# A change to a kernel

A Trainium2 kernel in raw Bass. Each change is traced through the code before it is run; then its result is given, and at the end why.

## The inputs

From the reference program:

~~~python
D_MODEL = 1024
BATCH = 1
SEQ = 512
DEPTH = 1
CHUNK = 64
N_META = 16
Q_BLOCK = 128
HEAD_DIM = 64
ROPE_DIM = HEAD_DIM // 4
ROPE_THETA = 500000.0
SB_HEADS = 8
DSA_HEADS = 8
KV_LATENT = 128
NOPE_DIM = HEAD_DIM - ROPE_DIM
IDX_HEADS = 8
IDX_DIM = 64
TOPK_MAX = 256
N_GROUPS = 4
EXP_PER_GROUP = 8
N_EXPERTS = N_GROUPS * EXP_PER_GROUP
TOP_E = 2
D_EXPERT = 512
EXPERT_BLOCK = 128
NORM_EPS = 1e-6
SB_W = SB_HEADS * HEAD_DIM
DSA_W = DSA_HEADS * HEAD_DIM
SPLITS = (SB_W, SB_W, SB_W, DSA_W, KV_LATENT, ROPE_DIM, IDX_HEADS * IDX_DIM, IDX_DIM, IDX_HEADS, D_MODEL, D_MODEL)
IN_WIDTH = 3 * SB_W + DSA_W + KV_LATENT + ROPE_DIM + IDX_HEADS * IDX_DIM + IDX_DIM + IDX_HEADS + 2 * D_MODEL
D_MIX = D_MODEL
CONV_CH = D_MIX // 2
CONV_GROUPS = 8
CONV_K = 3
N_HEADS = 8
N_KV_HEADS = 2
ATTN_WIDTH = N_HEADS * HEAD_DIM
KV_WIDTH = N_KV_HEADS * HEAD_DIM
IN_WIDTH_2 = 3 * CONV_CH + ATTN_WIDTH + 2 * KV_WIDTH
WINDOW = 128
BLOCK = 128
N_BUCKETS = 32
MAX_DISTANCE = 128
def setup_inputs(seed=0):
    out = dict(first_inputs(seed))
    for name, value in second_inputs(seed + 1).items():
        if name != "x":
            out[name + "_2"] = value
    return out
def setup_inputs(seed=0):
    import zlib
    import numpy as np
    out = dict(_drawn_inputs(seed))
    spreads = {}
    factors = {'b_group': 2.943,
     'b_router': 2.982,
     'q_norm_g_2': 4.786,
     'k_norm_g_2': 4.656,
     'sinks_2': 200.0}
    for name, (base, spread) in spreads.items():
        noise = np.random.default_rng([zlib.crc32(name.encode()), seed]).standard_normal(out[name].shape)
        drawn = base * np.exp(spread * noise) if base else spread * noise
        out[name] = jnp.asarray(drawn.astype(out[name].dtype))
    for name, factor in factors.items():
        out[name] = (out[name] * factor).astype(out[name].dtype)
    return out
~~~

## The kernel

This version passes the check below. Parts that the changes do not touch are left out, as marked.

~~~python
import numpy as np
import concourse.bass as bass
from concourse import mybir
from concourse.alu_op_type import AluOpType as ALU
from contextlib import ExitStack
from functools import partial
F32 = mybir.dt.float32
F32R = mybir.dt.float32r
U32 = mybir.dt.uint32
I32 = mybir.dt.int32
ACT = mybir.ActivationFunctionType
AX = mybir.AxisListType.X
T = 512
# ... lines 14 to 16 left out
class Steps:
    def __init__(self, sem, by):
        self.sem, self.by, self.n, self.at, self.total = sem, by, 0, {}, None
    def __call__(self, *name):
        self.n += self.by
        if name:
            if self.total is None:
                assert name not in self.at, name
                self.at[name] = self.n
            else:
                assert self.at[name] == self.n, name
# ... lines 28 to 38 left out
    def then_inc(self, sem, value):
        return self
# ... lines 41 to 45 left out
    def wait_ge(self, sem, value):
        if value > self.seen.get(id(sem), 0):
            self.seen[id(sem)] = value
            if not self.counting:
                self.eng.wait_ge(sem, value)
# ... lines 51 to 86 left out
ARENA = 53200
# ... lines 88 to 90 left out
O_CST = 45184
O_WORK = 47360
C_ID, C_ONE, C_NEG, C_TRI, C_UP, C_TRIM, C_SEL, C_M8, C_BLK, C_IOTA, C_SWAP = (
    0, 128, 256, 384, 512, 640, 768, 1008, 1016, 1144, 1272)
C_N = 1400
V_MIX, V_FFN, V_FIN, V_N1, V_N2, V_BADA, V_COND, V_CONV, V_CG, V_AG, V_QG, V_KG = (
    0, 8, 16, 24, 32, 40, 88, 96, 108, 112, 116, 117)
V_N = 118
# ... lines 99 to 106 left out
        self.dv = counter(name + "_dve") if "dv" in has else None
        self.po = counter(name + "_pool") if "po" in has else None
# ... lines 109 to 113 left out
def build(nc, A, ctx):
    with nc.sbuf_tensor("arena", [128, ARENA], F32) as AR:
        pass
    PS = ctx.enter_context(nc.psum_tensor("psum", [128, 8, 512], F32))
# ... lines 118 to 134 left out
    def at(off, n):
        return AR[:, off:off + n]
# ... lines 137 to 143 left out
    CST = at(O_CST, C_N)
    VEC = at(O_CST + C_N, V_N)
    SMALL = O_CST + C_N + V_N
    assert SMALL <= O_WORK
    IDENT = CST[:, C_ID:C_ID + 128]
    ONE = CST[:, C_ONE:C_ONE + 128]
    NEG = CST[:, C_NEG:C_NEG + 128]
# ... lines 151 to 154 left out
    MOD = at(SMALL, 48)
    SC8 = at(SMALL + 140, 8)
    assert SMALL + 148 <= O_WORK
    OW = O_WORK
# ... lines 159 to 181 left out
    assert o <= O_XT, o
    SQ = at3(o_qi, 4, TK)
    RN = at(OW, TK)
    COS = at(OW + TK, TK)
    SIN = at(OW + 2 * TK, TK)
    T1 = at(OW + 3 * TK, TK)
    T2 = at(OW + 4 * TK, TK)
# ... lines 189 to 272 left out
    P = Stage(counter, "proj", "pe ac dv")
    UTR = [alias(2 * RING + 2112 * i, 2112) for i in range(3)] + [alias(o_kmb + 2048, 2112)]
    assert o_kmb + 2048 + 2112 <= O_XT
    WSP1 = [alias(o_qlat + 4 * T, 2048), alias(o_kmb, 2048), alias(OW + 6 * TK, 2048)]
# ... lines 277 to 279 left out
    UR = at3(OW + 3 * TK, 8, 128)
    VM = at(OW + 6 * TK + 2048, T)
    RI = at(2 * RING + 3 * 2112, T)
    RK = at(2 * RING + 3 * 2112 + T, TK)
    assert 2 * RING + 3 * 2112 + T + TK <= 4 * RING
# ... lines 285 to 481 left out
        for kt in range(4):
# ... lines 483 to 490 left out
    def proj_dv(dv):
# ... lines 492 to 509 left out
            if nb == 2:
                co, si, t1, t2, ou = (pair(x) for x in (co, si, t1, t2, ou))
            dv.tensor_tensor(t1, a, co, ALU.mult).then_inc(*P.dv())
            dv.tensor_tensor(t2, b, si, ALU.mult).then_inc(*P.dv(name, "read"))
            dv.wait_ge(*P.dv[name, "read"])
            dv.tensor_tensor(ou, t1, t2, ALU.add).then_inc(*P.dv(name))
        dv.wait_ge(*N1.dv["out", 7])
        for k in range(4):
            v = parts(UTR[k], 2)
            dv.wait_ge(*P.ac["ut", k])
            dv.tensor_tensor(v[:, 1], UT[:, 2 * k:2 * k + 2, :], v[:, 0].bitcast(F32), ALU.subtract).then_inc(*P.dv("ut", k))
        for j in range(4):
            ahead(j)
            if j % 2:
                dv.wait_ge(*P.pe["chunk", j])
                dv.tensor_copy(pair(KA[:, j, :]), PS[:, 2 * j:2 * j + 2, 0:264]).then_inc(*P.dv("ka", j))
        for j in range(4):
            ahead(4 + j)
            if j % 2:
                dv.wait_ge(*P.pe["chunk", 4 + j])
                dv.tensor_scalar(QA[:, j, :], PS[:, j, :], 0.125, None, ALU.mult).then_inc(*P.dv("qa", j))
        for j in (1, 3):
            dv.wait_ge(*P.pe["va", j])
            dv.tensor_copy(VA[:, j, :], PS[:, 4 + j, :]).then_inc(*P.dv("va", j))
        dv.tensor_copy(UR.rearrange("p k (r m) -> p k r m", r=8),
                       UT[:, :, 0:META].unsqueeze(2).to_broadcast([128, 8, 8, META])).then_inc(*P.dv("ur"))
        dv.wait_ge(*P.pe["vm"])
        dv.tensor_tensor(VM.rearrange("p (h d) -> p h d", h=8), PS[:, 0, :].rearrange("p (h d) -> p h d", h=8),
                         CST[:, C_M8:C_M8 + 8].unsqueeze(2).to_broadcast([128, 8, 64]), ALU.mult).then_inc(*P.dv("vm"))
        for j in range(4):
            ahead(8 + j)
            if j % 2:
                dv.wait_ge(*P.pe["chunk", 8 + j])
                dv.tensor_scalar(QBN[:, j, :], PS[:, 1 + j, :], 0.125, None, ALU.mult).then_inc(*P.dv("qbn", j))
        dv.wait_ge(*d_tab.end())
        ahead(13)
        rotate("rb", RB, PS[:, 1, :], 128, T, META, RB)
        ahead(14)
        rotate("kr", pair(KR), PS[:, 6:8, 0:264], 128, TK, 0, KR)
        ahead(15)
        dv.wait_ge(*d_zero.end())
        dv.wait_ge(*P.pe["ckv", 0])
        dv.tensor_copy(CKV[:, 0:4, :], PS[:, 0, :].rearrange("p (a b) -> p a b", a=4)).then_inc(*P.dv("ckv", 0))
        dv.wait_ge(*P.pe["ckv", 1])
        dv.tensor_copy(CKV[0:16, 4, :], PS[0:16, 1, 0:128]).then_inc(*P.dv("ckv", 1))
        ahead(16)
        rotate("rk", PS[0:16, 2:4, 0:264], PS[0:16, 4:6, 0:264], 16, TK, 0, RK)
        dv.wait_ge(*P.pe["wi"])
        dv.tensor_copy(WI, PS[:, 0, 0:32].rearrange("p (a b) -> p a b", a=4)).then_inc(*P.dv("wi"))
        ahead(17)
        rotate("ri", RI, PS[:, 7, :], 128, T, META, RI)
        for j in range(4):
            ahead(17 + j)
            if j % 2:
                dv.wait_ge(*P.pe["chunk", 17 + j])
                dv.tensor_copy(QI[:, j, :], PS[:, 3 + j, :]).then_inc(*P.dv("qi", j))
            if j == 1:
                dv.wait_ge(*N1.ac["cond"])
                sums(dv, 8)
                dv.wait_ge(*P.pe["chunk", 19])
                dv.tensor_copy(VM2, VM).then_inc(*P.dv("vm2"))
                for kt in range(4):
                    weights_dv(dv, 0, kt)
        dv.wait_ge(*S.ac["meta soft"])
        dv.scalar_tensor_tensor(PM, PS[:, 7, :], 0.0, EM, ALU.max, ALU.add).then_inc(*S.dv("meta"))
        for x in (1, 3, 5, 7):
            h = LATENT[x]
            dv.wait_ge(*P.pe["qlat", h if h > 3 else 3])
            dv.tensor_copy(QLAT[:, h, :], PS[:, 3 + x % 4, :]).then_inc(*P.dv("qlat", h))
        sums(dv, 7)
        wait_all(dv, P)
    def proj_po(po):
        po.wait_ge(*P.pe["chunk", 19])
        po.memset(KMB, 0.0).then_inc(*S.po("zero"))
        po.wait_ge(*S.po["zero"])
        for h in range(8):
            p0 = 64 * (h % 2)
            ins = po.tensor_copy(KMB[p0:p0 + 64, h // 2, 16 * h:16 * h + 16], KA[p0:p0 + 64, h // 2, 0:META])
        ins.then_inc(*S.po("kmb"))
        po.wait_ge(*S.po["kmb"])
# ... lines 590 to 595 stand in the diff
    OFF = [0, 512, 896, 1152]
    def by_tile(off):
        return [at(off + OFF[kt], NQ[kt]) for kt in range(4)]
# ... lines 599 to 604 stand in the diff
    def region(h, kt, a):
        i = h % 2
        return PS[:, 3 * i + 1, 0:128] if kt == 3 else PS[:, 3 * i + kt, a:T]
    PLACE = (1, 0, 2, 3)
    def ada_at(c):
        return at3(PLACE[c % 4] * RING, 8, 512)
    def scores_of(pe, h):
        j, p0 = h // 2, 64 * (h % 2)
        for kt in range(4):
            c = META + 128 * kt
            pe.matmul(region(h, kt, 128 * kt), KA[p0:p0 + 64, j, c:c + 128], QA[p0:p0 + 64, j, 128 * kt:T],
                      kt < 3, False).then_inc(*S.pe("z", h, kt))
    def stick_sp(sp):
        sp.wait_ge(*d_rot.end())
        fetch(sp, 3, 3 * RING, A["wada"][3], "wada", 3)
        for c in range(4, 12):
            sp.wait_ge(*S.pe["ada", c - 4])
            fetch(sp, PLACE[c % 4], PLACE[c % 4] * RING, A["wada"][c], "wada", c)
        wait_all(sp, P)
        for i in range(2):
            sp.wait_ge(*S.pe["ada", 9 - i])
            fetch(sp, i, i * RING, A["wp1"][6 + i], "gates", i)
        wait_all(sp, S)
    def stick_pe(pe):
        bank = [None] * 8
        def claim(*bs):
            for b in bs:
                if bank[b] is not None:
                    pe.wait_ge(*bank[b])
        def scores(h):
            i = h % 2
            claim(3 * i, 3 * i + 1, 3 * i + 2)
            scores_of(pe, h)
        for h in range(8):
            i, j, p0 = h % 2, h // 2, 64 * (h % 2)
            if h < 7:
                scores(h + 1)
# ... lines 642 to 656 stand in the diff
                for c in range(c0, c1):
                    pe.wait_ge(*S.dv["ada", c])
                    for k in range(4):
                        ins = pe.matmul(PS[:, 3 * i + 2, 4 * (c - c0) + k:4 * (c - c0) + k + 1],
                                        ada_at(c)[:, 0, 128 * k:128 * k + 128], ONE[:, 0:1], False, True)
                    ins.then_inc(*S.pe("ada", c))
                bank[3 * i + 2] = S.dv["mod", h]
            if h % 2 == 0:
                claim(6)
            for kt in range(4):
                pe.wait_ge(*S.po["a", h, kt])
                ins = pe.matmul(PS[p0:p0 + 64, 6, 128 * kt:T], VA[:, kt, 64 * h:64 * h + 64], EX[i][kt], kt == 0, kt == 3)
            ins.then_inc(*S.pe("y", h))
            if h % 2 == 1:
                bank[6] = S.dv["ya", j]
        pe.wait_ge(*S.ac["meta a"])
        for j in range(4):
            claim(j)
            pe.matmul(PS[:, j, :], VM2[:, 128 * j:128 * j + 128], PM, True, True).then_inc(*S.pe("meta y", j))
        wait_all(pe, S)
    def softplus(ac, z, e, *name):
        ac.activation(e, z, ACT.Abs).then_inc(*S.ac())
        ac.wait_ge(*S.ac.now())
        ac.activation(e, e, ACT.Exp, scale=-1.0).then_inc(*S.ac())
        ac.wait_ge(*S.ac.now())
        ac.activation(e, e, ACT.Ln, bias=1.0).then_inc(*S.ac(*name))
    def weights_ac(ac, h, kt):
        if h == 1 and kt == 0:
            ac.wait_ge(*S.dv["meta"])
        if h > 1 and kt == 0:
            ac.wait_ge(*S.pe["y", h - 2])
            ac.wait_ge(*S.pe["sel", h - 2])
        ac.wait_ge(*S.pe["z", h, 3 if kt == 1 else kt])
        if kt == 3:
            ac.wait_ge(*S.dv["keep", h, 1])
        softplus(ac, region(h, kt, 128 * kt), EX[h % 2][kt], "soft", h, kt)
    def stick_ac(ac):
        for h in range(8):
            for m, kt in enumerate((3, 2, 1, 0)):
                if h < 7:
                    weights_ac(ac, h + 1, m)
                ac.wait_ge(*S.pe["later", h, kt])
                for x in AFTER[kt]:
                    ac.activation(EX[h % 2][x], region(h, x, 128 * x), ACT.Exp).then_inc(*S.ac("a", h, x))
        ac.wait_ge(*S.pe["sel", 7])
        ac.activation(PM, PS[:, 7, :], ACT.Exp).then_inc(*S.ac("meta a"))
        wait_all(ac, S)
    step = [0]
    def sums(dv, count):
        for _ in range(count):
            c, k = step[0] // 8, step[0] % 8
            if c == 12:
                return
            step[0] += 1
            w = ada_at(c)
            if k == 0:
                dv.wait_ge(*ring[PLACE[c % 4]]["wada", c])
                dv.tensor_scalar(w[:, 0, :], w[:, 0, :], SC8[:, 0:1], None, ALU.mult).then_inc(*S.dv("ada", c, 0))
            else:
                dv.wait_ge(*S.dv["ada", c, k - 1])
                dv.scalar_tensor_tensor(w[:, 0, :], w[:, k, :], SC8[:, k:k + 1], w[:, 0, :], ALU.mult, ALU.add).then_inc(
                    *(S.dv("ada", c, k) if k < 7 else S.dv("ada", c)))
    def weights_dv(dv, h, kt):
        if h > 1 and kt == 0:
            dv.wait_ge(*S.pe["y", h - 2])
            dv.wait_ge(*S.pe["sel", h - 2])
        dv.wait_ge(*S.ac["soft", h, kt])
        dv.scalar_tensor_tensor(PT[h % 2][kt], region(h, kt, 128 * kt), 0.0, EX[h % 2][kt], ALU.max, ALU.add).then_inc(
            *S.dv("keep", h, kt))
    def stick_dv(dv):
        for h in range(8):
            if h < 7:
                for kt in range(4):
                    weights_dv(dv, h + 1, kt)
                    sums(dv, 3)
                c0, c1 = ada_done(h - 1) if h else 0, ada_done(h)
                dv.wait_ge(*S.pe["ada", c1 - 1])
                dv.tensor_tensor(MOD[:, 4 * c0:4 * c1], PS[:, 3 * (h % 2) + 2, 0:4 * (c1 - c0)],
                                 VEC[:, V_BADA + 4 * c0:V_BADA + 4 * c1], ALU.add).then_inc(*S.dv("mod", h))
            if h % 2 == 1:
                dv.wait_ge(*S.pe["y", h])
                dv.tensor_copy(YA[:, h // 2, :], PS[:, 6, :]).then_inc(*S.dv("ya", h // 2))
        for j in range(4):
            dv.wait_ge(*S.pe["meta y", j])
            dv.wait_ge(*S.dv["ya", j])
            dv.tensor_tensor(YA[:, j, :], YA[:, j, :], PS[:, j, :], ALU.add).then_inc(*S.dv("y", j))
        wait_all(dv, S)
# ... lines 744 to 749 stand in the diff
                if made == "a":
                    po.wait_ge(*S.ac["a", h, x])
                    strict(po, EX[h % 2][x][:, 0:128], "a", h, x)
# ... lines 753 to 758 stand in the diff
    YB = QI
    o_va = O_TEMP + 8 * TK + 4 * TK + 4 * T
    RS = [at(o_va + TK * i, TK) for i in range(2)]
    QM = at3(o_va + 2 * TK, 4, 128)
    PB = at3(OW, 4, TK)
    PTR = at3(OW + 4 * TK, 5, 512)
    SCM = [at(OW + (4 + i) * TK + 2560, TK) for i in range(2)]
    o = OW + 6 * TK + 2560
    M8 = at(o, 8)
    MX = at(o + 8, 4)
    SM = at(o + 12, 4)
    assert o + 16 <= ARENA
    GAB = at3(2 * RING, 16, T)
    def keys_of(n):
        nk = META + 128 * (n + 1)
        np_ = 1 if nk <= 512 else 2
        return nk, np_, nk // np_
    def sparse_sp(sp):
        for i in range(2, 4):
            sp.wait_ge(*D.pe["gate", 4 * i - 5])
            fetch(sp, i % 2, (i % 2) * RING, A["wp1"][6 + i], "gates", i)
        for i in range(2):
            sp.wait_ge(*D.pe["gate", 11 + 4 * i])
            fetch(sp, i, i * RING, A[("wupa", "wupb")[i]], "up", i)
        wait_all(sp, D)
    def sparse_pe(pe):
        bank = [None] * 8
        made = [0]
        def claim(*bs):
            for b in bs:
                if bank[b] is not None:
                    pe.wait_ge(*bank[b])
        def gate():
            i = made[0]
            made[0] += 1
            claim(7)
            pe.wait_ge(*ring[(i // 4) % 2]["gates", i // 4])
            w = at3(((i // 4) % 2) * RING, 8, 512)
            for k in range(8):
                ins = pe.matmul(PS[:, 7, :], w[:, k, 128 * (i % 4):128 * (i % 4) + 128], UT[:, k, META:TK], k == 0, k == 7)
            ins.then_inc(*D.pe("gate", i))
            bank[7] = D.ac["gate", i]
        def index(n):
            nk, np_, w = keys_of(n)
            for h in range(8):
                j, p0, b = h // 2, 64 * (h % 2), 2 * (h % 2)
                claim(*range(b, b + np_))
                for i in range(np_):
                    ins = pe.matmul(PS[:, b + i, 0:w], QI[p0:p0 + 64, j, 128 * n:128 * n + 128], KI[p0:p0 + 64, i * w:i * w + w],
                                    True, True)
                ins.then_inc(*D.pe("index", n, h))
                for x in range(b, b + np_):
                    bank[x] = D.ac["index", n, h]
        def logits(n, g):
            nk, np_, w = keys_of(n)
            pe.wait_ge(*D.po["qm", n, g])
            for h in range(4):
                b = 2 * (h % 2)
                claim(*range(b, b + np_))
                for i in range(np_):
                    pe.matmul(PS[:, b + i, 0:w], QLAT[:, 4 * g + h, 128 * n:128 * n + 128], CKT[:, i * w:i * w + w], True, False)
                    ins = pe.matmul(PS[:, b + i, 0:w], QM[:, h, :], KR[:, i * w:i * w + w], False, True)
                ins.then_inc(*D.pe("logits", n, g, h))
                for x in range(b, b + np_):
                    bank[x] = D.dv["logits", n, g, h]
        def latent(n, g):
            pe.wait_ge(*D.dv["p", n, g, 3])
            for k in range(n + 2):
                m = 128 if k <= n else 16
                b = 4 + k % 2
                claim(b)
                for h in range(4):
                    ins = pe.transpose(PS[0:m, b, 128 * h:128 * h + 128], PB[:, h, 128 * k:128 * k + m], IDENT)
                ins.then_inc(*D.pe("turn", n, g, k))
                bank[b] = (D.dv if k % 2 else D.ac)["pt", n, g, k]
            claim(6)
            for k in range(n + 2):
                m = 128 if k <= n else 16
                pe.wait_ge(*(D.dv if k % 2 else D.ac)["pt", n, g, k])
                ins = pe.matmul(PS[:, 6, :], CKV[0:m, k, :], PTR[0:m, k, :], k == 0, k == n + 1)
# ... lines 839 to 880 left out
        before = None
# ... lines 882 to 944 left out
        before = None
# ... lines 946 to 985 left out
        before = None
# ... lines 987 to 1000 left out
    assert o <= o_qi
    WSPU = [alias(x + 2048 * i, 2048) for x in (o_qi + 4 * T, OW) for i in range(2)]
    assert o_qi + 4 * T + 4096 <= O_TEMP + 21904
    ZR = [alias(2 * RING + 2048 * i, 2048) for i in range(4)]
    GS = [at(OW + 4096 + 512 * i, 512) for i in range(3)]
# ... lines 1006 to 1157 left out
    assert o + RING <= O_XT
    o = OW
# ... lines 1160 to 1162 left out
    o = SMALL
# ... lines 1164 to 1172 left out
    assert o <= SMALL + 140
    RB8 = at(OW + 5672, 8)
    HOT = at(OW + 5680, 128)
# ... lines 1176 to 1199 left out
    assert o <= O_XT
# ... lines 1201 to 1410 left out
        for kt in range(4):
# ... lines 1412 to 1702 left out
    assert o >= O_TEMP + 16384
# ... lines 1704 to 1708 left out
    assert o <= O_XT, o
    o = OW
    S8 = at3(o, 8, 256)
    SQ4 = [at(OW + 512 * i, 512) for i in range(4)]; o += 2048
# ... lines 1713 to 1715 left out
    assert o == OW + 5672
    RW, RR = at(OW + 5808, 16), at(OW + 5824, 16)
    assert OW + 5840 <= ARENA
# ... lines 1719 to 1854 left out
        before = [None] * 8
# ... lines 1856 to 1981 left out
        before[3] = F.dv["score", 3]
# ... lines 1983 to 1990 left out
        before[0], before[1], before[2], before[6] = F.dv["mean", 3], F.dv["normed", 3], F.dv["normed", 3], F.ac["y square", 3]
# ... lines 1992 to 2235 left out
    H2 = at3(OW, 8, T)
# ... lines 2237 to 2247 left out
    assert o <= 2 * O_TEMP
# ... lines 2249 to 2262 left out
    assert o <= O_CST, o
# ... lines 2264 to 2271 left out
    assert o <= ARENA
    NUM2 = at(OW + 4096, 128)
    NUMF = at(OW + 4352, 128)
    PX2 = at(OW + 4224, 128)
    AH = [at3(OW + 512 * i, 4, 128) for i in range(NB)]
    BH = [at3(OW + 512 * (NB + i), 4, 128) for i in range(NB)]
# ... lines 2278 to 2282 left out
    assert o + 2048 <= 2 * O_TEMP
# ... lines 2284 to 2296 left out
    def norm3_sums(pe, i):
        pe.wait_ge(*N3.ac["square", i])
        for n in range(4):
            first = i == 0 and n == 0
            ins = pe.matmul(PS[:, 3, 0:4] if first else PS[:, 3, n:n + 1], SQ8[i][:, 128 * n:128 * n + 128],
                            CST[:, C_SEL + 127:C_SEL + 131] if first else NEG[:, 0:1], first, i == 7 and n == 3)
# ... lines 2303 to 2470 left out
    assert o <= 16384
    late = [O_TEMP + 2 * DT * i for i in range(3)] + late
    assert late[2] + 2 * DT <= O_TEMP + 2048
    rows += [O_TEMP + 2048 + 1024 * i for i in range(6)]
    o = O_TEMP + 128 * SMALL_T
    assert rows[-1] + 1024 == o
# ... lines 2477 to 2482 left out
    assert o <= 2 * O_TEMP
# ... lines 2484 to 2489 left out
    assert o <= O_IT
    FB = late[3]
    assert late[6] == FB + 6 * DT
    GGR = [alias(x, 2 * DT) for x in early + late[3:6] + late[0:1] + late[6:7] + late[1:3]]
    o = OW
# ... lines 2495 to 2500 left out
    assert o + 2048 <= 52624
# ... lines 2502 to 3118 left out
def layout(i):
# ... lines 3120 to 3158 left out
    sel = np.zeros((128, 240), f); sel[:, 112:128] = -1
    blk = (P_ // 64 == Q_ // 64) / 64
    cst = [P_ == Q_, np.ones((128, 128)), -np.ones((128, 128)), -(P_ >= Q_).astype(f), P_ < Q_,
           -((P_ // 16 == Q_ // 16) & (P_ >= Q_)).astype(f), sel, P_ // 16 == r(8)[None], blk, Q_ + 0 * P_, P_ == (Q_ ^ 8)]
# ... lines 3163 to 3210 left out
~~~

## The check

Each version is built for the chip and then run in the instruction-level simulator with its race detector on. The run must end, and the outputs must be finite and agree with the reference within bounds. A version can fail by a data race, a semaphore race, a deadlock, NaN or inf, wrong values, a read of memory that it has not written, or a refusal by the build. The simulator fills memory that was never written with NaN and refuses most reads of bytes that still belong to an earlier tile. The race detector takes semaphore waits and drains, with what follows from them, as order. Queue order serves between TensorE's matmuls and transposes, except in the row-tile case below; on another engine it does not order a compute instruction's write after an earlier compute instruction's read, whatever the distance. It also counts as data races, when nothing orders them, two engines on one PSUM bank and 32-partition quadrant, reads included; two matmuls from different row tiles of one tiling mode into one bank and quadrant; and two Pool instructions in which different Q7 cores both read or both write the same 16 partitions, the cores being counted from each operand's start partition. A wait on an engine's compute instruction covers its earlier compute instructions. Most reads of SBUF or PSUM bytes last written under another tensor's name are refused, padding included.

## Change 1, to the kernel above

~~~diff
--- before.py
+++ after.py
@@ -590,6 +590,7 @@
         for kt in range(4):
             po.wait_ge(*S.dv["keep", 0, kt])
             strict(po, PT[0][kt][:, 0:128], "keep", 0, kt)
+        later_sums(po, 0)
         wait_all(po, P)
     S = Stage(counter, "stick", "pe ac dv po")
     NQ = [T - 128 * kt for kt in range(4)]
@@ -599,6 +600,9 @@
     EX = [by_tile(OW + 2560 * i) for i in range(2)]
     PT = [by_tile(OW + 2560 * i + 1280) for i in range(2)]
     EM = EX[1][0]
+    TWO = [at(O_WORK - 256 + 128 * i, 128) for i in range(2)]
+    MORE = [at(OW + 5120 + 256 * i, 256) for i in range(2)]
+    assert SMALL + 148 <= O_WORK - 256 and OW + 5120 + 512 <= ARENA
     AFTER = {3: (), 2: (2,), 1: (3, 1), 0: (0,)}
     def ada_done(h):
         return min(12, 3 * (9 + 4 * min(h, 6)) // 8)
@@ -642,15 +646,23 @@
             for kt in (3, 2, 1, 0):
                 pe.wait_ge(*S.po["keep", h, kt])
                 ins = pe.matmul(region(h, kt, 128 * kt), TRI, PT[i][kt], False, kt == 3)
-                for k2 in range(kt + 1, 4):
-                    ins = pe.matmul(region(h, kt, 128 * k2), NEG, PT[i][k2], False, k2 == 3)
+                if kt == 2:
+                    ins = pe.matmul(region(h, 2, 384), NEG, PT[i][3], False, True)
+                if kt == 1:
+                    pe.matmul(region(h, 1, 256)[:, 0:128], NEG, PT[i][2][:, 0:128], False, False)
+                    pe.wait_ge(*S.po["two", h])
+                    ins = pe.matmul(region(h, 1, 384), NEG, TWO[i], False, True)
+                if kt == 0:
+                    pe.matmul(region(h, 0, 128)[:, 0:128], NEG, PT[i][1][:, 0:128], False, False)
+                    pe.wait_ge(*S.po["more", h])
+                    ins = pe.matmul(region(h, 0, 256), NEG, MORE[i], False, True)
                 ins.then_inc(*S.pe("later", h, kt))
                 for x in AFTER[kt]:
                     bank[3 * i + x % 3 if x < 3 else 3 * i + 1] = S.ac["a", h, x]
             sel = CST[:, C_SEL + 112 - 16 * h:C_SEL + 240 - 16 * h]
-            for kt in range(4):
-                ins = pe.matmul(PS[:, 7, 128 * kt:T], sel, PT[i][kt], False, h == 7 and kt == 3)
-            ins.then_inc(*S.pe("sel", h))
+            pe.matmul(PS[:, 7, :], sel, PT[i][0], False, False)
+            pe.matmul(PS[:, 7, 128:256], sel, PT[i][1][:, 0:128], False, False)
+            pe.matmul(PS[:, 7, 256:T], sel, MORE[i], False, h == 7).then_inc(*S.pe("sel", h))
             c0, c1 = ada_done(h - 1) if h else 0, ada_done(h)
             if h < 7:
                 claim(3 * i + 2)
@@ -744,6 +756,15 @@
     def strict(po, x, *name):
         po.affine_select(out=x, in_=x, pattern=[[1, 128]], compare_op=ALU.is_gt, fill=0.0,
                          base=0, channel_multiplier=-1).then_inc(*S.po(*name))
+    def later_sums(po, h):
+        i = h % 2
+        if h > 1:
+            po.wait_ge(*S.pe["sel", h - 2])
+        po.wait_ge(*S.po["keep", h, 3])
+        po.tensor_tensor(TWO[i], PT[i][2][:, 128:256], PT[i][3], ALU.add).then_inc(*S.po("two", h))
+        po.tensor_tensor(MORE[i][:, 0:128], PT[i][1][:, 128:256], PT[i][2][:, 0:128], ALU.add).then_inc(*S.po())
+        po.wait_ge(*S.po["two", h])
+        po.tensor_tensor(MORE[i][:, 128:256], PT[i][1][:, 256:384], TWO[i], ALU.add).then_inc(*S.po("more", h))
     def stick_po(po):
         for h in range(8):
             for made, x in (("keep", 0), ("a", 2), ("a", 3), ("a", 1), ("keep", 1), ("a", 0), ("keep", 2), ("keep", 3)):
@@ -753,6 +774,8 @@
                 elif h < 7:
                     po.wait_ge(*S.dv["keep", h + 1, x])
                     strict(po, PT[(h + 1) % 2][x][:, 0:128], "keep", h + 1, x)
+            if h < 7:
+                later_sums(po, h + 1)
         wait_all(po, S)
     D = Stage(counter, "sparse", "pe ac dv po")
     OLAT = at3(O_TEMP + 8 * TK, 8, T)
~~~

### Trace

1. The hunks in order.
- `proj_po`: adds `later_sums(po, 0)` after the four `strict` calls for head 0 and before `wait_all(po, P)`.
- Layout: adds `TWO`, two buffers of 128 columns at O_WORK-256, and `MORE`, two of 256 columns at OW+5120.
- `stick_pe`: the NEG products for kt 2, 1, 0 now read `PT[i][3]`, `TWO[i]`, `MORE[i]` and two 128-column heads. The bank 7 `sel` product drops from four matmuls to three.
- `later_sums`: three Pool adds, with names `two` and `more` on `S.po`, and a wait on `sel` of h-2.
- `stick_po`: calls `later_sums(po, h + 1)` at the end of each trip for h < 7.

2. Do the sums give the same algebra? The tiles of `PT` have 512, 384, 256 and 128 columns, and tile k begins at query 128k. `TWO` = PT2[128:256] + PT3, which covers queries 384..511. `MORE[0:128]` = PT1[128:256] + PT2[0:128], queries 256..383. `MORE[128:256]` = PT1[256:384] + TWO, queries 384..511.
For kt=1 the old code added PT2 on 256..511 and PT3 on 384..511. The new code adds PT2[0:128] on 256..383 and `TWO` on 384..511, which is equal. For kt=0, PT1[0:128] goes to 128..255 and `MORE` to 256..511, also equal. For kt=2, PT3 goes to 384..511 as before. `sel` takes PT0 on all 512 columns, PT1[0:128] on 128..255 and `MORE` on 256..511, again equal. Only rounding order changes.

3. Shapes and PSUM. `region(h, 1, 256)[:, 0:128]` is bank 3i+1, columns 256..383. `region(h, 1, 384)` is 128 wide, like `TWO`. `region(h, 0, 256)` is 256 wide, like `MORE`. Start flags stay False in these groups. Every matmul stays inside one bank, and the Pool adds touch SBUF only. Operands are legal: all start at partition 0, so each Q7 core keeps its own 16 partitions.

4. Pool against Pool. `later_sums` reads the `PT[i][2]` and `PT[i][3]` heads that `strict` wrote. `po.wait_ge(*S.po["keep", h, 3])` covers those and the earlier `keep` 1 and 2. The DVE-written tails are covered by Pool's waits on `S.dv["keep", h, x]`, x = 0..3. The third add reads `TWO` after `po.wait_ge(*S.po["two", h])`. The second add writes a disjoint half of `MORE`.

5. Reuse of the two slots. For h=2, Pool waits for `sel` 0. On PE that follows the `TWO[0]` read in kt=1 and the `MORE[0]` reads in kt=0 and `sel` itself. DVE rewrites `PT[0]` for h=2 only after `S.pe["sel", 0]`, which PE issues after waiting for `more` 0, hence after all three Pool reads. For h=7, the wait is on `sel` 5. The slots are safe within the stage.

6. Deadlock? Head 0: `later_sums(po, 0)` needs only `keep` 0,3. PE at h=0, kt=1 needs `two` 0, issued in proj. In stick trip h, Pool's `("a", h, x)` operations need PE `later` of h, which needs `two` and `more` of h, made in trip h-1. At the trip's end Pool waits for `sel` h-1, which PE issues before trip h's `later`. The last trip, h=7, makes no sums; those for head 7 come from trip 6. No cycle.

7. Space of `TWO`. SMALL = 45184 + 1400 + 118 = 46702, and SMALL+148 = 46850. `TWO` covers 47104..47359, below O_WORK = 47360. No printed stick or proj buffer lies there.

8. Space of `MORE`. OW = 47360, so `MORE[0]` is OW+5120..5375 and `MORE[1]` is OW+5376..5631, ending at 52992 of 53200. `PT[1]` ends at OW+5120, so the stick tiles are clear. But head 0's sums run inside proj. There TK = 528 (T + META = 512 + 16), and `WSP1` has a third buffer `alias(OW + 6 * TK, 2048)`: OW+3168..5215. `MORE[0]` shares OW+5120..5215 with it, 96 columns. `VM` = OW+5216..5727 shares 160 more with `MORE[0]`, and all of `MORE[1]`.

9. Is `VM` finished? DVE issues `dv.tensor_copy(VM2, VM)` before `weights_dv(dv, 0, kt)`. Pool waits for `S.dv["keep", 0, 3]`, a later DVE increment, and a wait covers that engine's earlier instructions. PE reads `VM2`, not `VM`, in "meta y". That overlap closes. Where `PM` and `VM2` lie is left out, so a clash of `MORE` with them can be neither shown nor excluded.

10. Is `WSP1[2]` finished when Pool writes `MORE[0]`? Three buffers suggest that chunk c uses slot c % 3. The printed waits agree: `KMB` shares o_kmb with `WSP1[1]`, and its memset waits for `P.pe["chunk", 19]`, where 19 % 3 = 1. Slot 2 would then last serve chunk 20. Pool's only printed PE wait in proj before the sums is chunk 19. The other path is keep 0,3, then `soft` 0,3, then `z` 0,3, which covers whatever PE issued before head 0's scores.

11. Where do those scores stand against chunk 20? The PE body of proj is left out. DVE issues `weights_dv(dv, 0, kt)` at j == 1, ahead of `ahead(19)`, `ahead(20)` and the chunk 20 evacuation. This placement lets head 0's softplus overlap the remaining projections, and it fits scores issued before chunk 20. Head 0's scores use banks 0 to 2, while the last projections go to banks 3 to 6, so nothing printed forces them later. If the scores come first, no wait orders PE's reads of the tail of `WSP1[2]` against Pool's first `MORE[0]` writes.

12. Did the passing version already touch that range in proj? Head 0 uses `EX[0]` and `PT[0]`, OW..OW+2559. `EM` is OW+2560..3071. Both stop below 3168. The first stick tiles above that are for head 1, in the stick stage after proj's `wait_all`. So the printed layout keeps `WSP1[2]` intact through proj, and `later_sums(po, 0)` is the only printed head-0 write into it. The final `wait_all(po, P)` stands after the new call and cannot protect it.

13. Weighing. Algebra, slot reuse, Pool ordering and progress hold. The riskiest access is the `MORE[0]` write in proj, over the last 96 columns of `WSP1[2]`; the printed chunk 19 wait does not cover a chunk 20 use. It is harmless only if hidden PE order puts chunk 20 before head 0's scores. The likelier forecast is a data race between Pool and the chunk 20 weights, with wrong values a secondary effect. The hidden order and the hidden place of `PM` leave real doubt.

Verdict before the run: it fails with a data race (chance of passing: 42 in 100).

### Result

The version failed with a data race.

~~~text
RaceCondition: Single-core race (core 0)
WRITE(arena) without proper synchronization with prior op READ(rounded_50528_2048) which is PE instruction #777, but this WRITE is only synchronized with PE instructions through #753.
Prior Instruction I-1829 :  PE Matmult out=[dt.float32@psum_set+3072:[[4096, 128], [1, 512]]] in=[dt.float32r@rounded_38800_2112_set+544:[[2112, 128], [1, 512]], dt.float32r@rounded_50528_2048_set+1920:[[2048, 128], [1, 128]]] start_tensor_calc=False stop_tensor_calc=True tile_size=(128, 128) tile_position=(0, 0)  update:S[proj_pe]++1
Current Instruction I-22466 :  PL TensorTensor out=[dt.float32@arena_set+52480:[[53200, 128], [1, 128]]] in=[dt.float32@arena_set+49280:[[53200, 128], [1, 128]], dt.float32@arena_set+49536:[[53200, 128], [1, 128]]] op=AluOpType.add  update:S[stick_pool]++1
~~~

## Trying a fix

Trace steps 10 to 12 found it: the write at 52480 is `MORE[0]`. PE #777 reads `WSP1[2]` (50528 + 1920, so 52448..52575) into bank 6, chunk 20's; Pool is covered only through #753. `wait_all(po, P)` must precede the sums; it covers every proj read of `WSP1[2]`.

~~~diff
--- before.py
+++ after.py
@@ -591,6 +591,6 @@
             po.wait_ge(*S.dv["keep", 0, kt])
             strict(po, PT[0][kt][:, 0:128], "keep", 0, kt)
+        wait_all(po, P)
         later_sums(po, 0)
-        wait_all(po, P)
     S = Stage(counter, "stick", "pe ac dv po")
     NQ = [T - 128 * kt for kt in range(4)]
~~~

The wait puts all of proj's PE reads of `WSP1[2]`, #777 included, before the three adds, and `VM` is finished too. PE first needs `two` 0 in stick, and nothing printed in proj waits for `two` or `more`, so no cycle arises. The order of the Pool increments is unchanged. The main risk is `PM` or `VM2`, whose places are left out: either could share `MORE`'s columns and show as a second fault. Chance of passing: 73 in 100.

The patched version passed the check.

The pass confirms that the reported race is gone and that the left-out places of `PM` and `VM2` raise none; the patched version was not run on a chip. The patch cures the fault and keeps every sum, giving up only head 0's sums ahead of proj's end. That the read is chunk 20's and that `wait_all` covers all proj reads of `WSP1[2]` rest on left-out lines. "nothing printed in proj waits for `two`": `later_sums` does, for its own first add. "must precede the sums" is too strict: only the second add writes columns of `WSP1[2]`, so a wait before that add that reaches PE #777 and any later read of those columns would also serve.

## Why change 1 failed

The Trainium skill's overview, "Trainium Architecture — The Big Picture", states that engines run in parallel and synchronize only through semaphores. The message shows that no wait put PE #777 before Pool's write. Before the change, the first printed stick tiles in `WSP1[2]` were head 1's. DVE and Pool write theirs only after their own `wait_all` on `P`; ACT writes `EX[1]` in `stick_ac`, and its proj body is left out.

A chip could be harmed too (not run): Pool may overwrite weights before PE reads them.

The trace in hindsight. The forecast was right. Steps 8 and 10 to 12 decided it. Steps 10 and 11 inferred the slot order and the place of head 0's scores from printed waits, because the PE body of proj is left out. The message supports both: a read of `WSP1[2]` lies beyond what Pool's waits cover. Step 9's closing on `VM` was not contradicted. Its doubt about `PM` and `VM2` is settled for the patched version, which leaves `MORE` in place and passes; step 13's other doubt, the hidden PE order, is settled by the message.

To carry over. When a helper written for a later stage is also called inside the earlier one, compare each buffer it writes with that earlier stage's aliases, and check that its waits reach the last access, read or write, of every shared column.
